# A change to a kernel

A Trainium2 kernel in raw Bass. Each change is traced through the code before it is run; then its result is given, and at the end why.

## The inputs

From the reference program:

~~~python
D_MODEL = 1024
BATCH = 1
SEQ = 1024
DEPTH = 1
DEC_BATCH = 1
DEC_SEQ = 512
PAST_LEN = 128
D_S5 = D_MODEL // 2
S5_GROUP = 16
S5_GROUPS = D_S5 // S5_GROUP
S5_STATE = 64
N_DIR = 2
D_CONV = D_MODEL // 2
CONV_WIDTH = 3
N_MEM = 256
XATTN_HEADS = 4
XATTN_HEAD_DIM = D_MODEL // XATTN_HEADS
D_FF = -(-8 * D_MODEL // (3 * 256)) * 256
N_GATES = 2
D_IN = D_S5 + 3 * D_CONV + N_GATES * D_MODEL
EPS = 1e-6
DT_MIN = 1e-3
DT_MAX = 1e-1
kernel_name = "hybrid_s5_shortconv_memxattn_encoder"
~~~

The reference program's inputs, by name, type and shape:

~~~text
x_prompt: float32 [1, 1024, 1024]
x_sample: float32 [1, 512, 1024]
mem_prompt: float32 [1, 256, 1024]
mem_sample: float32 [1, 256, 1024]
norm_mix_g: float32 [1, 1024]
w_in: float32 [1, 1024, 4096]
b_gate: float32 [1, 2048]
s5_a_re: float32 [1, 2, 32, 64]
s5_a_im: float32 [1, 2, 32, 64]
s5_log_dt: float32 [1, 2, 32]
s5_b_re: float32 [1, 2, 32, 64, 16]
s5_b_im: float32 [1, 2, 32, 64, 16]
s5_c_re: float32 [1, 2, 32, 16, 64]
s5_c_im: float32 [1, 2, 32, 16, 64]
s5_d: float32 [1, 512]
w_glu_a: float32 [1, 512, 1024]
w_glu_b: float32 [1, 512, 1024]
conv_w: float32 [1, 3, 512]
w_conv_out: float32 [1, 512, 1024]
w_o: float32 [1, 1024, 1024]
norm_xattn_g: float32 [1, 1024]
norm_mem_g: float32 [1, 1024]
w_q: float32 [1, 1024, 1024]
w_kv: float32 [1, 1024, 2048]
w_xo: float32 [1, 1024, 1024]
norm_ffn_g: float32 [1, 1024]
w_gate_up: float32 [1, 1024, 5632]
w_down: float32 [1, 2816, 1024]
norm_final_g: float32 [1024]
~~~

## The kernel

This version passes the check below. Parts that the changes do not touch are left out, as marked.

~~~python
import math
import concourse.bass as bass
from concourse import mybir
F32 = mybir.dt.float32
F32R = mybir.dt.float32r
I32 = mybir.dt.int32
ALU = mybir.AluOpType
ACT = mybir.ActivationFunctionType
AX = mybir.AxisListType
P = 128
D = 1024
KT = D // P
T_PROMPT, T_SAMPLE = 1024, 512
T = T_PROMPT + T_SAMPLE
BLK = 512
NB = T // BLK
# ... lines 17 to 22 left out
FT = DFF // P
# ... lines 24 to 34 left out
SLOTW = 1024
RING = 6
STAGES = [("kv", 16, 1), ("u", 4, 3), ("conv", 12, 3), ("co", 4, 6), ("gate", 16, 3), ("glu", 8, 6),
# ... lines 38 to 45 left out
CHUNKS = FT // 2
GRP, HB = T // 2, T // 4
RINGF, RAWS = 6, 3
G_STEPS = FT
G_ENTRIES, G_RAWS = 7 * FT + 4 * CHUNKS, 6 * CHUNKS
PAIR0 = 14
# ... lines 52 to 61 left out
class Count:
    def __init__(self, sem):
        self.sem, self.n, self.raised = sem, 0, 0
    def up(self, ins, k=1):
# ... lines 66 to 75 left out
def build(nc, io, scratch):
# ... lines 77 to 119 left out
    NT0 = at("NT0", 86, [BLK])
# ... lines 121 to 133 left out
    TT = at("TT", 60.5, [2, BLK])
# ... lines 135 to 144 left out
    TG = at("TG", 72.5, [2, BLK])
# ... lines 146 to 155 left out
    NT = at("NT", 88, [BLK])
# ... lines 157 to 161 left out
    PT = at("PT", 72, [2, 2, BLK])
    QL = at("QL", 80, [2, 2, BLK])
# ... lines 164 to 170 left out
    EH = [low(f"EH{n}", kb, [BLK], F32R) for n, kb in enumerate(RINGS)]
    EL = [low(f"EL{n}", kb + 2, [BLK], F32R) for n, kb in enumerate(RINGS)]
    SW = [at(f"SW{n}", 48 + 2 * n, [BLK]) for n in range(4)]
    UP1, UP2 = at("UP1", 56, [HB]), at("UP2", 57.5, [HB])
    RAW = [at(f"RAW{n}", 60 + 4 * n, [SLOTW]) for n in range(RAWS)]
# ... lines 176 to 184 left out
    PS = [nc.alloc_psum_tensor(f"bank{i}", [P, BLK], F32) for i in range(8)]
    sem = {}
    def S(name):
        if name not in sem:
            sem[name] = nc.alloc_semaphore(name)
        return sem[name]
    raw = [S("raw_even"), S("raw_odd")]
    whi, wlo = S("weights_hi"), S("weights_lo")
    res, evac = S("results"), S("evacuated")
    def loop(eng, times):
        return eng.Fori(0, times)
    block = nc.Block()
    block.__enter__()
    def zcols(b):
        return slice(b * BLK + (b == 2), (b + 1) * BLK + (b == 2))
    def blk(b):
        return slice(b * BLK, (b + 1) * BLK)
# ... lines 202 to 211 left out
    def raw_count(r, i):
        return 16 * (r // RAWS + 1) + 32 * i
    def operand(kind, rg, ru):
        gate, up = RAW[rg % RAWS], RAW[ru % RAWS]
        return (gate[:, 0:BLK], SW[1][:], gate[:, BLK:], SW[2][:], SW[0][:], up[:, BLK:], SW[3][:])[kind]
    def down_operand(m, rd):
        return RAW[(rd + m // 2) % RAWS][:, m % 2 * BLK:(m % 2 + 1) * BLK]
# ... lines 219 to 224 left out
    def _(sp):
        def weights(n, parity, i=0):
            if not (isinstance(i, int) and n + 2 * i < 2):
                sp.wait_ge(wlo, n - 1 + 2 * i)
            sp.dma_start(WR[:, parity, :], tile_of(io["W_all"], n + 2 * i)).then_inc(raw[parity], 16)
# ... lines 230 to 323 left out
        with loop(nc.sync, 8) as i:
            for par in range(2):
                weights(SLOT0["gate"] + par + 2, par, i)
# ... lines 327 to 359 left out
            sp.dma_start(XR[:, k, :], io["xT"][k]).then_inc(S(f"xr_in{k}"), 16)
        def wo(i, more_x):
            for par in range(2):
                weights(SLOT0["wo"] + par + 2, par, i)
                if more_x:
                    sp.wait_ge(evac, RES0["wo"] + NB * (par + 1) + 2 * NB * i)
                    sp.dma_start(XR[:, par, :], tile_of(io["xT"], 2 * i + par + 2)).then_inc(S(f"xr_in{par}"), 16)
        with loop(nc.sync, 3) as i:
            wo(i, True)
        wo(3, False)
        def queries(i):
            for par in range(2):
                weights(SLOT0["q"] + par + 2, par, i)
                sp.wait_ge(evac, RES0["q"] + NB * (par + 1) + 2 * NB * i)
                sp.dma_start(tile_of(Q_d, 2 * i + par), QS[:, par, :]).then_inc(S(f"q_stored{par}"), 16)
        def load_memory(h):
            sp.dma_start(KL[:, h % 2], K_d[2 * h:2 * h + 2].rearrange("e p m -> p e m")
                         ).then_inc(S(f"memory_in{h % 2}"), 16)
            sp.dma_start(VL[:, h % 2], VV_d[2 * h:2 * h + 2].rearrange("e p m d -> p e m d")
                         ).then_inc(S(f"memory_in{h % 2}"), 16)
        def load_queries(n):
            h, b = divmod(n, NB)
            sp.dma_start(QL[:, n % 2], Q_d[2 * h:2 * h + 2, :, blk(b)].rearrange("e p t -> p e t")
                         ).then_inc(S(f"queries_in{n % 2}"), 16)
        queries(0)
        for par in range(2):
            sp.wait_ge(S(f"kv_stored{par}"), 128)
            sp.wait_ge(S(f"q_stored{par}"), 16)
        for n in range(2):
            load_memory(n)
        sp.wait_ge(S("rms"), 2 * NB)
        for n in range(2):
            load_queries(n)
        with nc.sync.Fori(1, 4) as i:
            queries(i)
        for par in range(2):
            sp.wait_ge(S(f"q_stored{par}"), 64)
        for n in range(2, HEADS * NB):
            h, b = divmod(n, NB)
            sp.wait_ge(S("scores"), 2 * (n - 1))
            load_queries(n)
            if b == 0 and h >= 2:
                sp.wait_ge(S("att_out"), 2 * NB * (h - 1))
                load_memory(h)
# ... lines 404 to 412 stand in the diff
        f0 = SLOT0["ffn"]
        for g in range(2):
            r, n = G_RAWS * g, G_ENTRIES * g
# ... lines 416 to 433 stand in the diff
                    if g == 0:
                        sp.wait_ge(S("y_first"), k + 2)
                    elif k >= POOL_TILES:
                        sp.wait_ge(S("y_out"), (KT - POOL_TILES) * b + k + 2 - POOL_TILES)
                    else:
                        sp.wait_ge(S("y_out_pool"), POOL_TILES * (b + 1))
                    sp.dma_start(io["yT"][k:k + 2, :, gcol(g, b)].rearrange("k p t -> p k t"),
                                 HR[:, k:k + 2, gcol(g, b)]).then_inc(S("out_stored"), 16)
        sp.wait_ge(S("out_stored"), 16 * 2 * KT)
    @block.gpsimd
    def _(pool):
        step = Count(S("pool_step"))
        def then(ins):
            step.up(ins)
            pool.wait_ge(step.sem, step.n)
        def tt(out, a, b, op):
            then(nc.gpsimd.tensor_tensor(out, a, b, op))
        then(nc.gpsimd.memset(ACC[:], 0.0))
        with loop(nc.gpsimd, 4) as i:
            for par in range(2):
                n = 2 * i + par
                pool.wait_ge(S("x_sq"), n + 1)
                pool.wait_ge(S("x_acc"), n)
                nc.gpsimd.tensor_tensor(ACC[:], ACC[:], SQ[:, par, :], ALU.add).then_inc(S("x_acc"), 1)
        pool.wait_ge(S("consts_in"), 7 * 16)
        pool.wait_ge(S("params_made"), 1)
        pool.wait_ge(S("rms"), NB)
        AR, AI, CR, CI, CIS = (PA[:, j, :] for j in (3, 4, 5, 6, 7))
        T1, T2 = TX[:, 0:GD], TX[:, GD:2 * GD]
        plus, minus = sgn[:, 0:1], sgn[:, 1:2]
        step.up(nc.gpsimd.memset(PR[:, 0, :], 1.0))
        then(nc.gpsimd.memset(PI[:, 0, :], 0.0))
        for k in range(1, NPOW):
            tt(T1, PR[:, k - 1, :], AR, ALU.mult)
            tt(T2, PI[:, k - 1, :], AI, ALU.mult)
            tt(PR[:, k, :], T1, T2, ALU.subtract)
            tt(T1, PR[:, k - 1, :], AI, ALU.mult)
            tt(T2, PI[:, k - 1, :], AR, ALU.mult)
            tt(PI[:, k, :], T1, T2, ALU.add)
        for out, src, n, sign, down in ((PVR, PR, C, 1.0, 0), (PVI, PI, C, plus, 0),
                                        (PWR, PR, NPOW, minus, 1), (PWI, PI, NPOW, -1.0, 1)):
            for d in range(2):
                a = src[:, 0:n, d * GROUPS:(d + 1) * GROUPS]
# ... lines 477 to 481 left out
        for d in range(2):
            if d:
                pool.wait_ge(S("bb_stored"), 16)
            for dst, src in ((BX, "BX"), (BY, "BY"), (CX, "CX"), (CY, "CY")):
                pool.dma_start(dst[:], io[src][d]).then_inc(S("bc_in"), 16)
            pool.wait_ge(S("bc_in"), 64 * (d + 1))
            cr, ci = (a[:, d * GROUPS:(d + 1) * GROUPS].unsqueeze(2).to_broadcast([P, GROUPS, GP])
                      for a in (CR, CIS))
            bt = TX[:, 0:GROUPS * GP].rearrange("p (g q) -> p g q", q=GP)
            tt(bt, BY[:], ci, ALU.mult)
            tt(BBX[:], BX[:], cr, ALU.mult)
            tt(BBX[:], BBX[:], bt, ALU.add)
            tt(bt, BX[:], ci, ALU.mult)
            tt(BBY[:], BY[:], cr, ALU.mult)
            tt(BBY[:], BBY[:], bt, ALU.subtract)
            pool.dma_start(BB_d[d], BBX[:]).then_inc(S("bb_stored"), 16)
            with loop(nc.gpsimd, 4) as i:
                step.enter(i, 8)
                for par in range(2):
                    g0 = 8 * i + 4 * par
                    made = 16 * d + 4 * i + 2 * par
                    def powers(a, n):
                        a = a[:, 0:n, bass.ds(d * GROUPS + g0, 4)]
                        return a.rearrange("p k g -> p g k").unsqueeze(3).to_broadcast([P, 4, n, GP])
                    def values(a, n):
                        return a[:, bass.ds(g0, 4), :].unsqueeze(2).to_broadcast([P, 4, n, GP])
                    def cut(a, n):
                        return a[:, 0:4 * n * GP].rearrange("p (g k q) -> p g k q", g=4, q=GP)
                    v, w = cut(TB[:, par, :], C), cut(TC[:, par, :], NPOW)
                    pool.wait_ge(S(f"tables_stored{par}"), 32 * (4 * d + i))
                    tt(v, values(BBX, C), powers(PVR, C), ALU.mult)
                    tt(cut(TX, C), values(BBY, C), powers(PVI, C), ALU.mult)
                    nc.gpsimd.tensor_tensor(v, v, cut(TX, C), ALU.add).then_inc(S("tables_made"), 1)
                    pool.wait_ge(S("tables_made"), made + 1)
                    pool.dma_start(V_d[:, bass.ds(g0, 4), d, :],
                                   TB[:, par, 0:4 * P].rearrange("p (g c) -> p g c", g=4)
                                   ).then_inc(S(f"tables_stored{par}"), 16)
                    tt(w, values(CX, NPOW), powers(PWR, NPOW), ALU.mult)
                    tt(cut(TX, NPOW), values(CY, NPOW), powers(PWI, NPOW), ALU.mult)
                    nc.gpsimd.tensor_tensor(w, w, cut(TX, NPOW), ALU.add).then_inc(S("tables_made"), 1)
                    pool.wait_ge(S("tables_made"), made + 2)
                    pool.dma_start(W_d[:, bass.ds(g0, 4), NPOW * GP * d:NPOW * GP * (d + 1)],
                                   TC[:, par, :].rearrange("p (g c) -> p g c", g=4)
                                   ).then_inc(S(f"tables_stored{par}"), 16)
                step.leave(4)
        with loop(nc.gpsimd, 4) as i:
            for b in range(2):
# ... lines 529 to 534 stand in the diff
            for k in range(POOL_TILES):
                h = HR[:, k, gcol(1, b)]
                nc.gpsimd.tensor_tensor(h, h, RB[:, gcol(1, b)], ALU.mult).then_inc(S("y_out_pool"), 1)
    @block.tensor
    def _(pe):
        def product(out, w, x, first, last, onto=False):
            pe_mm = nc.tensor.matmul
            pe_mm(out, w[1], x[0], start=first, stop=False, skip_group_check=onto)
            pe_mm(out, w[0], x[1], start=False, stop=False, skip_group_check=onto)
            return pe_mm(out, w[0], x[0], start=False, stop=last, skip_group_check=onto)
        def wts(par, c):
            return WHI[:, par, c * P:(c + 1) * P], WLO[:, par, c * P:(c + 1) * P]
        def xin(k, b):
            return XN[:, 0, k, blk(b)], XN[:, 1, k, blk(b)]
        def dense(q, i, each, par, tiles, ins):
            for r, (cols, b) in enumerate((t, b) for t in tiles for b in range(NB)):
                pe.wait_ge(evac, q + r - RING + 1 + each * i)
                for k, c in enumerate(cols):
                    last = product(bank(q + r)[:], wts(par, c), ins(k, b), k == 0, k == len(cols) - 1)
                last.then_inc(res, 1)
        def last_pair(name, norm):
            q = RES0[name] + NB * (KT - 2)
            pe.wait_ge(wlo, SLOT0[name] + KT - 1)
            dense(q, 0, 0, 0, K8, xin)
            q += NB
            pe.wait_ge(wlo, SLOT0[name] + KT)
            for k in range(KT):
                for b in range(NB):
                    if k == 0:
                        pe.wait_ge(evac, q + b - RING + 1)
                    last = product(bank(q + b)[:], wts(1, k), xin(k, b), k == 0, k == KT - 1)
                    if k == KT - 1:
                        last.then_inc(res, 1)
                if k < KT - 1:
                    last.then_inc(S("xn_free"), 1)
        def slots(name, times, tiles, ins, first=0):
            per = NB * len(tiles)
            with nc.tensor.Fori(first, times) as i:
                for par in range(2):
                    pe.wait_ge(wlo, SLOT0[name] + par + 1 + 2 * i)
                    dense(RES0[name] + per * par, i, 2 * per, par, tiles, ins)
        K8 = [list(range(KT))]
        K4 = [list(range(HT)), list(range(HT, 2 * HT))]
        def first_pair(name, ready, norm=None):
# ... lines 579 to 587 left out
            if norm is not None:
# ... lines 589 to 591 left out
            for b in range(NB):
# ... lines 593 to 596 left out
                if norm is not None and b == 0:
# ... lines 598 to 610 left out
        def sums(norm, acc, blocks=range(NB)):
            if norm:
                pe.wait_ge(S("squares_added"), KT * norm)
# ... lines 614 to 630 left out
        def value(half, j):
            par = j % 2
            pe.wait_ge(wlo, KT + 4 * half + j + 1)
            for m in range(M2 // P):
                rows = slice(m * P, (m + 1) * P)
                for kk in range(2):
                    k, cols = 2 * j + kk, slice(kk * BLK, (kk + 1) * BLK)
# ... lines 638 to 651 left out
        with nc.tensor.Fori(2, 4) as i:
# ... lines 653 to 669 left out
        pe.wait_ge(evac, RES0["gate"])
# ... lines 671 to 706 left out
        with nc.tensor.Fori(1, 8) as i:
# ... lines 708 to 711 left out
        slots("gate", 8, K8, xin)
        pe.wait_ge(evac, RES0["glu"])
        pe.wait_ge(S("scan"), SCAN_STEPS * 5)
        def s5b(i):
            for par in range(2):
                q = 2 * i + par
                pe.wait_ge(S(f"s5b_in{par}"), 32 * (i + 1))
                for g in range(QUAD):
# ... lines 720 to 724 left out
                    for c0, n, slot in ((0, NCP, 0), (NCP, NCS, SLOT_S)):
                        o = out[:, c0:c0 + n]
                        nc.tensor.matmul(o, ML[par][:, g, :], u[:, c0:c0 + n], start=True, stop=False)
                        for d in (1, 0):
                            h = H[:, slot:slot + n, bass.ds(d * GROUPS + QUAD * q + g, 1)].rearrange("p s o -> p (s o)")
# ... lines 730 to 734 left out
        with nc.tensor.Fori(1, 4) as i:
# ... lines 736 to 745 left out
        def scores(n):
            h, b = divmod(n, NB)
            par, mem = n % 2, slice(b * BLK // T_PROMPT * NMEM, (b * BLK // T_PROMPT + 1) * NMEM)
# ... lines 749 to 768 left out
        def weighted(n):
# ... lines 770 to 773 left out
            for e in range(2):
                for m in range(2):
                    last = nc.tensor.matmul(PS[6 + e][:], VL[:, h % 2, e, 2 * (b * BLK // T_PROMPT) + m, :],
# ... lines 777 to 791 left out
        def ffn_step(n, p, s, g, first=False):
            for j, (bk, op) in enumerate(PRODUCTS):
                pe.wait_ge(S("entry_lo"), n + j + 1)
# ... lines 795 to 813 left out
        def down(n, p, d):
            for m in range(4):
                pe.wait_ge(S("entry_lo"), n + m + 1)
                for k in range(2):
                    if m == 0:
                        pe.wait_ge(S("act_lo"), 4 * d + 2 * k + 2)
                    for r in range(4):
                        used = 4 * m + r - 3
                        if k == 0 and not (isinstance(d, int) and 16 * d + used <= 0):
                            pe.wait_ge(S("down_added"), 16 * d + used)
# ... lines 824 to 833 left out
        for g in range(2):
            n, s, d = G_ENTRIES * g, G_STEPS * g, CHUNKS * g
            ffn_step(n, 0, s, g, first=True)
            ffn_step(n + 7, 1, s + 1, g)
            def pair(i):
                ffn_step(n + PAIR0 + 18 * i, 2, s + 2 + 2 * i, g)
                if isinstance(i, int) and i == 0:
                    pe.wait_ge(S("rms"), NB * 3 + 2 * g)
                down(n + PAIR0 + 7 + 18 * i, 3, d + i)
                ffn_step(n + PAIR0 + 11 + 18 * i, 1, s + 3 + 2 * i, g)
            if g:
                final_sums(0)
            pair(0)
            with nc.tensor.Fori(1, CHUNKS - 2) as i:
                pair(i)
            pair(CHUNKS - 2)
            down(n + G_ENTRIES - 4, 2, d + CHUNKS - 1)
        final_sums(1)
    @block.scalar
    def _(act):
        def copy(out, in_, scale=1.0):
            return nc.scalar.activation(out, in_, ACT.Copy, scale=scale)
        def hi(m, q, i=0, each=0, di=1):
            par = m % 2
            act.wait_ge(raw[par], 16 * (m // 2 + 1) + 16 * di * i)
# ... lines 859 to 868 left out
        act.wait_ge(raw[0], 16)
# ... lines 870 to 886 left out
        act.wait_ge(raw[1], 16)
# ... lines 888 to 896 left out
        with nc.scalar.Fori(1, 4) as i:
# ... lines 898 to 954 left out
        with nc.scalar.Fori(1, 8) as i:
            s5a(i)
        def gate(i):
            for par in range(2):
                hi_pair("gate", i, NB, par)
# ... lines 960 to 962 left out
                for b in range(NB):
                    n = NB * par + b
                    act.wait_ge(evac, RES0["gate"] + n + 1 + 2 * NB * i)
# ... lines 966 to 969 left out
        with loop(nc.scalar, 8) as i:
            gate(i)
# ... lines 972 to 990 left out
        def residual(name, norm):
            def pair(i):
                for par in range(2):
                    j = 2 * i + par
                    hi_pair(name, i, NB, par)
                    act.wait_ge(evac, RES0[name] + NB * (par + 1) + 2 * NB * i)
                    if not isinstance(i, int):
                        act.wait_ge(S("squares_added"), KT * (norm - 1) + j - 1)
                        apart()
                    nc.scalar.activation(SQ2[:, par, :], one(HR, j), ACT.Square).then_inc(S("squares"), 1)
            pair(0)
            with nc.scalar.Fori(1, 3) as i:
                pair(i)
# ... lines 1004 to 1007 left out
        def square(norm, k, made, out):
            act.wait_ge(evac, made)
            if k >= 2:
                act.wait_ge(S("squares_added"), KT * (norm - 1) + k - 1)
# ... lines 1012 to 1028 left out
        with nc.scalar.Fori(1, 4) as i:
# ... lines 1030 to 1058 left out
        def next_hi(kind, n, p, s, rg, ru, i):
            if kind in (0, 2):
                act.wait_ge(S(f"raw{rg % RAWS}"), raw_count(rg, i))
            elif kind == 5:
                act.wait_ge(S(f"raw{ru % RAWS}"), raw_count(ru, i))
            else:
                act.wait_ge(S("combined"), 4 * s + {1: 2, 3: 3, 4: 1, 6: 4}[kind])
            entry_hi(n, p, operand(kind, rg, ru))
        def down_hi(m, n, p, rd, i):
            act.wait_ge(S(f"raw{(rd + m // 2) % RAWS}"), raw_count(rd + m // 2, i))
# ... lines 1069 to 1072 left out
        def ffn_step(n, p, s, odd, rg, ru, follow, rd, ng, nu, i, fresh=False, head=False):
            for j in range(7):
# ... lines 1075 to 1084 left out
                if j == 0:
                    next_hi(6, n + 6, q, s, rg, ru, i)
# ... lines 1087 to 1090 left out
                elif ng is not None:
# ... lines 1092 to 1108 left out
        def final_square(g, k, out):
            act.wait_ge(S("down_added"), 16 * (CHUNKS * (g + 1) - 1) + 2 * (k + 1))
# ... lines 1111 to 1122 left out
        for kind in range(1):
            next_hi(kind, kind, kind, 0, 0, 1, 0)
# ... lines 1125 to 1140 left out
        for g in range(2):
            n, s, d, r = G_ENTRIES * g, G_STEPS * g, CHUNKS * g, G_RAWS * g
# ... lines 1143 to 1146 left out
            def pair(i, last=False):
                q = r + 4 if not isinstance(i, int) else r + 4 + 6 * i
                ii = 0 if isinstance(i, int) else i
                ffn_step(n + PAIR0 + 18 * i, 2, s + 2 + 2 * i, 0, q, q + 1, "D", q + 2, q + 4, q + 5, ii)
                down(n + PAIR0 + 7 + 18 * i, 3, s + 3 + 2 * i, d + i, q + 4, q + 5, ii)
                if not last:
                    ffn_step(n + PAIR0 + 11 + 18 * i, 1, s + 3 + 2 * i, 1, q + 4, q + 5, "S", None, q + 6, q + 7, ii)
                else:
                    ffn_step(n + PAIR0 + 11 + 18 * i, 1, s + 3 + 2 * i, 1, q + 4, q + 5, "D", q + 6,
                         q + 8 if g == 0 else None, q + 9, 0)
            if g:
                final_roots(0)
            pair(0)
            with nc.scalar.Fori(1, CHUNKS - 2) as i:
                pair(i)
            pair(CHUNKS - 2, last=True)
            act_hi(s + G_STEPS - 1, 1, 0)
            act_hi(s + G_STEPS - 1, 1, 1)
            if g == 0:
                m0 = n + G_ENTRIES + 2
                x_hi(1, 0)
                for m in range(4):
                    act.wait_ge(S("down_made"), 16 * (d + CHUNKS - 1) + 4 * m + 4)
                    next_hi(2 + m, m0 + m, (2 + m) % RINGF, s + G_STEPS, r + G_RAWS, r + G_RAWS + 1, 0)
# ... lines 1171 to 1183 left out
    def _(dve):
        step = Count(S("vector_step"))
        def then(ins):
            step.up(ins)
            dve.wait_ge(step.sem, step.n)
        V = nc.vector
        def tt(out, a, b, op):
            then(V.tensor_tensor(out, a, b, op))
        def ts(out, a, s1, s2, op0, op1=None):
            then(V.tensor_scalar(out, a, s1, s2, op0, op1) if op1 is not None
                 else V.tensor_scalar(out, a, s1, None, op0))
        def lo(m, di_i=0):
            par = m % 2
            dve.wait_ge(whi, m + 1 + di_i)
            V.tensor_tensor(WLO[:, par, :], WR[:, par, :], WHI[:, par, :].bitcast(F32), ALU.subtract
                            ).then_inc(wlo, 1)
        def rest(out, full, part):
            return V.tensor_tensor(out, full, part.bitcast(F32), ALU.subtract)
        def newton(r, total, scratch):
            t = scratch[:, 0:r.shape[-1]]
            tt(t, r, r, ALU.mult)
            then(V.scalar_tensor_tensor(out=t, in0=total, scalar=D * EPS, in1=t, op0=ALU.add, op1=ALU.mult))
            ts(t, t, -0.5 / D, 1.5, ALU.mult, ALU.add)
# ... lines 1207 to 1213 left out
        def exp_range(x):
            ts(X12, x, 0.5, -87.0, ALU.mult, ALU.max)
            ts(X12, X12, 88.0, None, ALU.min)
            ts(X13, X12, LOG2E, ROUND + 127.0, ALU.mult, ALU.add)
            ts(X14, X13, -(ROUND + 127.0), None, ALU.add)
            then(V.scalar_tensor_tensor(out=X12, in0=X14, scalar=-LN2_HI, in1=X12, op0=ALU.mult, op1=ALU.add))
            then(V.scalar_tensor_tensor(out=X12, in0=X14, scalar=-LN2_LO, in1=X12, op0=ALU.mult, op1=ALU.add))
            ts(X13.bitcast(I32), X13.bitcast(I32), 23, None, ALU.logical_shift_left)
        def exp_series(out):
            terms = 9
            ts(X15, X12, 1.0 / math.factorial(terms), None, ALU.mult)
            for n in range(terms - 1, 0, -1):
                then(V.scalar_tensor_tensor(out=X15, in0=X15, scalar=1.0 / math.factorial(n), in1=X12,
                                            op0=ALU.add, op1=ALU.mult))
            then(V.scalar_tensor_tensor(out=X15, in0=X15, scalar=1.0, in1=X13, op0=ALU.add, op1=ALU.mult))
            tt(out, X15, X15, ALU.mult)
        def parameters(part):
# ... lines 1231 to 1235 left out
            elif part == 2:
                tt(AR, A_RE, DT, ALU.mult)
                tt(AI, A_IM, DT, ALU.mult)
                ts(X11, AI, 1.0 / (2 * math.pi), ROUND, ALU.mult, ALU.add)
                ts(X11, X11, -ROUND, None, ALU.add)
                for turn in TWO_PI:
                    then(V.scalar_tensor_tensor(out=AI, in0=X11, scalar=-turn, in1=AI, op0=ALU.mult, op1=ALU.add))
# ... lines 1243 to 1249 left out
            elif part == 5:
                dve.wait_ge(S("sines"), 2)
                tt(X10, X10, X10, ALU.mult)
                ts(X10, X10, -2.0, 1.0, ALU.mult, ALU.add)
                tt(AR, E, X10, ALU.mult)
                tt(AI, E, X9, ALU.mult)
                ts(X11, AR, -1.0, None, ALU.add)
                tt(X12, A_RE, A_RE, ALU.mult)
                tt(X13, A_IM, A_IM, ALU.mult)
                tt(X12, X12, X13, ALU.add)
                then(V.reciprocal(X12, X12))
            elif part == 6:
                tt(X13, X11, A_RE, ALU.mult)
                tt(X14, AI, A_IM, ALU.mult)
                tt(X13, X13, X14, ALU.add)
# ... lines 1265 to 1267 left out
                tt(X13, X13, X14, ALU.subtract)
# ... lines 1269 to 1273 left out
        for k in range(KT):
            dve.wait_ge(S("mem_hi"), k + 1)
            V.scalar_tensor_tensor(out=MN[:, 1, k, :], in0=MEM[:, k, :], scalar=gains[:, 1, k:k + 1],
                                   in1=MN[:, 0, k, :].bitcast(F32), op0=ALU.mult, op1=ALU.subtract
# ... lines 1278 to 1281 left out
            V.tensor_tensor(MACC[:], MACC[:], MSQ[:, k % 2, :], ALU.add).then_inc(S("mem_acc"), 1)
# ... lines 1283 to 1288 left out
        def x_tile(i, par):
            n = 2 * i + par
            dve.wait_ge(S("x_hi"), n + 1)
            V.scalar_tensor_tensor(out=one(XN[:, 1], n), in0=XS[:, par, :], scalar=gains[:, 0, bass.ds(n, 1)],
                                   in1=one(XN[:, 0], n).bitcast(F32), op0=ALU.mult, op1=ALU.subtract
# ... lines 1294 to 1311 left out
        with V.Fori(2, 4) as i:
# ... lines 1313 to 1347 left out
        for col in (0, T_PROMPT + 1, T + 2):
            step.up(V.memset(Z[:, col:col + 1], 0.0))
        dve.wait_ge(step.sem, step.n)
        with loop(V, 2) as i:
            step.enter(i, 2)
            for jj in range(2):
# ... lines 1354 to 1361 left out
                for b in range(NB):
# ... lines 1363 to 1365 left out
                    V.tensor_tensor(Z[:, b * BLK + 1 + (b == 2):(b + 1) * BLK + 1 + (b == 2)], TT[:, b % 2, :],
# ... lines 1367 to 1371 left out
                for w, z in ((0, 0), (2, 2)):
                    then(V.scalar_tensor_tensor(out=XC[:], in0=Z[:, z:z + T + 1], scalar=tap[:, w:w + 1],
                                                in1=XC[:], op0=ALU.mult, op1=ALU.add)) if w == 0 else \
                        V.scalar_tensor_tensor(out=XC[:], in0=Z[:, z:z + T + 1], scalar=tap[:, w:w + 1],
                                               in1=XC[:], op0=ALU.mult, op1=ALU.add).then_inc(S("conv"), 1)
# ... lines 1377 to 1413 left out
        for slot in (0, SLOT_S):
            then(V.memset(H[:, slot, :], 0.0))
        def s5a(i):
            for par in range(2):
# ... lines 1418 to 1423 left out
                V.tensor_tensor(lag0, lag0, DM[0:GP, bass.ds(2 * it, 2), :], ALU.add).then_inc(S("lags_staged"), 1)
# ... lines 1425 to 1437 left out
        def advance(slot, both):
# ... lines 1439 to 1445 left out
            nxt = seqs(H, slot + 1)
            scan.up(V.tensor_tensor(S1[:, 0:n, :], seqs(H, slot), wide(LR), ALU.mult))
            real = scan.n
            scan.up(V.tensor_tensor(S2[0:half, 0:n, :], seqs(H, slot, half, P), wide(LI, half, P), ALU.mult))
            scan.up(V.tensor_tensor(S2[half:P, 0:n, :], seqs(H, slot, 0, half), wide(LI, 0, half), ALU.mult))
            dve.wait_ge(scan.sem, real)
            scan.up(V.tensor_tensor(nxt, nxt, S1[:, 0:n, :], ALU.add))
            dve.wait_ge(scan.sem, scan.n)
            scan.up(V.tensor_tensor(nxt, nxt, S2[:, 0:n, :], ALU.add))
            dve.wait_ge(scan.sem, scan.n)
        def gates(i, both, slot, steps):
            for par in range(2):
                lo(SLOT0["gate"] + par + 1, 2 * i)
                for b in range(NB):
                    n = NB * par + b
                    src = take(RES0["gate"] + n, i, 2 * NB)
# ... lines 1462 to 1464 left out
                for s in range(steps[par]):
                    advance(slot + steps[0] * par + s, both is not False)
        gates(0, "first", 0, (8, 8))
        with V.Fori(1, 4) as i:
# ... lines 1469 to 1471 left out
        with V.Fori(4, 7) as i:
# ... lines 1473 to 1477 left out
        for k in range(HT):
            dve.wait_ge(S("y_hi"), k + 1)
            V.tensor_tensor(YHL[:, 1, k].rearrange("p (c t) -> p c t", t=C),
                            YL[:, k].rearrange("p t c -> p c t"),
                            YHL[:, 0, k].rearrange("p (c t) -> p c t", t=C).bitcast(F32), ALU.subtract
                            ).then_inc(S("y_lo"), 1)
        with loop(V, 4) as i:
            step.enter(i, 2 * NB)
            for par in range(2):
# ... lines 1487 to 1497 left out
                for b in range(NB):
# ... lines 1499 to 1506 left out
                    V.tensor_tensor(SB[:, blk(b)], SB[:, blk(b)], G2L[:, par, blk(b)], ALU.add
# ... lines 1508 to 1512 left out
        def add_squares(norm, k, sq):
            dve.wait_ge(S("squares"), KT * (norm - 1) + k + 1)
            dve.wait_ge(S("squares_added"), KT * (norm - 1) + k)
            V.tensor_tensor(ACC2[:], ACC2[:], sq, ALU.add).then_inc(S("squares_added"), 1)
        def residual(name, norm, first):
            def pair(i):
                for par in range(2):
                    j = 2 * i + par
                    lo(SLOT0[name] + par + 1, 2 * i)
                    if first:
                        dve.wait_ge(S(f"xr_in{par}"), 16 * (i + 1))
                    for b in range(NB):
                        src = take(RES0[name] + NB * par + b, i, 2 * NB)
                        h = one(HR, j)[:, blk(b)]
                        V.tensor_tensor(h, src, XR[:, par, blk(b)] if first else h, ALU.add).then_inc(evac, 1)
                    if par or not isinstance(i, int):
                        add_squares(norm, j - 1, SQ2[:, 1 - par, :])
            then(V.memset(ACC2[:], 0.0))
            pair(0)
            with V.Fori(1, 3) as i:
                pair(i)
            def last(j):
                for b in range(NB):
# ... lines 1536 to 1539 left out
                    V.tensor_tensor(h, src, XR[:, j % 2, blk(b)] if first else h, ALU.add).then_inc(evac, 1)
            def split(k):
                dve.wait_ge(S("hn_hi"), KT * (norm - 1) + k + 1)
                V.scalar_tensor_tensor(out=XN[:, 1, k, :], in0=HR[:, k, :], scalar=gains[:, norm + 1, k:k + 1],
                                       in1=XN[:, 0, k, :].bitcast(F32), op0=ALU.mult, op1=ALU.subtract
# ... lines 1545 to 1568 left out
        with V.Fori(1, 4) as i:
# ... lines 1570 to 1575 left out
                dve.wait_ge(S("scores"), 2 * n + half + 1)
                lts = slice(2 * half, 2 * half + 2)
                then(V.reduce_max(smx[:, par, lts], PS[2 * par + half][:].rearrange("p (l m) -> p l m", l=2), AX.X))
                V.tensor_scalar(snm[:, par, lts], smx[:, par, lts], -SCALE, None, ALU.mult).then_inc(S("maxima"), 1)
        def probs(n):
            par = n % 2
            dve.wait_ge(S("exps"), 4 * (n + 1))
            then(V.reciprocal(sri[:, par, :], ssm[:, par, :]))
            for lt in range(4):
                V.tensor_scalar(PB[:, par, lt, :], PB[:, par, lt, :], sri[:, par, lt:lt + 1], None, ALU.mult
                                ).then_inc(S("probs"), 1)
        for n in range(2):
            maxima(n)
            probs(n)
        for n in range(HEADS * NB):
            h, b = divmod(n, NB)
            dve.wait_ge(S("p_turned"), 2 * n + 1)
            if n >= 2:
                dve.wait_ge(S("att_out"), 2 * (n - 1))
            V.tensor_copy(PT[:, n % 2, 0, :], PS[4][:]).then_inc(S("pt_staged"), 1)
            if n + 2 < HEADS * NB:
                maxima(n + 2)
            for e in range(2):
                dve.wait_ge(S("o_hi"), 2 * n + e + 1)
                V.tensor_tensor(XN[:, 1, 2 * h + e, blk(b)], PS[6 + e][:], XN[:, 0, 2 * h + e, blk(b)].bitcast(F32),
                                ALU.subtract).then_inc(S("o_lo"), 1)
            if n + 2 < HEADS * NB:
                probs(n + 2)
        then(V.memset(ACC2[:], 0.0))
        def xo_pair(i):
            for par in range(2):
                j = 2 * i + par
                if not (isinstance(i, int) and i == 3 and par):
                    lo(SLOT0["xo"] + par + 1, 2 * i)
                for b in range(NB):
                    h = one(HR, j)[:, blk(b)]
                    V.tensor_tensor(h, take(RES0["xo"] + NB * par + b, i, 2 * NB), h, ALU.add).then_inc(evac, 1)
                if par or not (isinstance(i, int) and i == 0):
                    add_squares(2, j - 1, SQ2[:, 1 - par, :])
        xo_pair(0)
        with V.Fori(1, 3) as i:
            xo_pair(i)
        xo_pair(3)
        add_squares(2, KT - 1, SQ2[:, 1, :])
# ... lines 1620 to 1643 stand in the diff
            dve.wait_ge(*made)
            V.tensor_tensor(out[:], PS[bk][:, 0:HB], kept[:], ALU.add).then_inc(S("summed"), 1)
        def gated(s, b):
            dve.wait_ge(S("silu"), 2 * s + b + 1)
            dve.wait_ge(S("summed"), 5 * s + (4, 3)[b])
            up, gate = (UP1, UP2)[b], (SG1, SG2)[b]
            V.tensor_tensor(up[:], up[:], gate[:], ALU.mult).then_inc(S("acts"), 1)
        def gated_lo(s, kk, b):
            dve.wait_ge(S("act_hi"), 2 * s + b + 1)
            rest(AF[:, 1, kk, acol(b)], (UP1, UP2)[b][:], AF[:, 0, kk, acol(b)]).then_inc(S("act_lo"), 1)
        def ffn_step(n, p, s, odd, rg, ru, follow, rd, ng, nu, i, fresh=False, head=False):
            for j in range(7):
                if j == 1:
                    with_first(U2T, 1, S1T, (S("first_kept"), s + 1), j, s)
                if j == 3:
                    with_first(U3T, 1, S1T, (S("first_kept"), s + 1), j, s)
                if j == 4:
                    if not (isinstance(s, int) and s == 0):
                        dve.wait_ge(S("act_lo"), 2 * s)
                    with_first(UP2, 2, U3T, (S("summed"), 5 * s + 2), j, s)
                if j == 5:
                    with_first(UP1, 3, U3T, (S("summed"), 5 * s + 2), j, s)
                if j == 6:
                    with_first(G2T, 2, U2T, (S("summed"), 5 * s + 1), j, s)
                q = (p + 6 + j) % RINGF
                if j == 0:
                    next_lo(6, n + 6, q, s, rg, ru, i)
                elif follow == "S":
                    next_lo(j - 1, n + 6 + j, q, s + 1, ng, nu, i)
                elif j < 5:
                    entry_lo(n + 6 + j, q, down_operand(j - 1, rd))
                elif ng is not None:
                    next_lo(j - 5, n + 6 + j, q, s + 1, ng, nu, i)
                if j in (1, 2) and not fresh:
                    gated(s - 1, j - 1)
                if j == 3 and not fresh:
                    gated_lo(s - 1, 1 - odd, 0)
                    gated_lo(s - 1, 1 - odd, 1)
                if head:
                    final_add(0, j, FS)
        def down_add(d, g, m):
            for r in range(4):
                dve.wait_ge(S("down_made"), 16 * d + 4 * m + r + 1)
                h = HR[:, 2 * m + r // 2, gcol(g, r % 2)]
                V.tensor_tensor(h, PS[4 + r][:, 0:HB], h, ALU.add).then_inc(S("down_added"), 1)
        def down(n, p, s, d, g, ng, nu, i):
            for m in range(4):
                down_add(d, g, m)
                next_lo(2 + m, n + 6 + m, (p + 6 + m) % RINGF, s, ng, nu, i)
        def normed(g, out, half, b):
            for a in range(HT):
                k = half * HT + a
                last = V.scalar_tensor_tensor(out=XF[out][:, a, :], in0=HR[:, k, gcol(g, b)],
                                              scalar=gains[:, 3, k:k + 1], in1=RB[:, gcol(g, b)],
                                              op0=ALU.mult, op1=ALU.mult)
            return last
        def xf(j):
            return XF[j][:]
        def x_lo(g, j):
            dve.wait_ge(S("x_high"), 7 * g + j + 1)
            V.tensor_tensor(XL[j][:], xf(j), XH[j][:].bitcast(F32), ALU.subtract).then_inc(S("x_ready"), 1)
        def final_add(g, k, sq):
            dve.wait_ge(S("final_squares"), KT * g + k + 1)
            dve.wait_ge(S("final_added"), KT * g + k)
            V.tensor_tensor(FA[:], FA[:], sq[:], ALU.add).then_inc(S("final_added"), 1)
        def final_reciprocals(g):
            for b in range(2):
                dve.wait_ge(S("root"), NB * 3 + 2 * g + b + 1)
                newton(RB[:, gcol(g, b)], sums_bank(b)[:, 0:HB], NT).then_inc(S("rms"), 1)
                dve.wait_ge(S("rms"), NB * 3 + 2 * g + b + 1)
        def norm_reciprocal(b):
            dve.wait_ge(S("root"), NB * 2 + b + 1)
# ... lines 1716 to 1723 stand in the diff
        then(normed(0, T3, 0, 1))
        tt(xf(T1), xf(T3), xf(B11), ALU.subtract)
        x_lo(0, 0)
        then(normed(0, B22, 1, 1))
        entry_lo(1, 1, operand(1, 0, 1))
        entry_lo(2, 2, operand(2, 0, 1))
        V.tensor_tensor(xf(T2), xf(B22), xf(T1), ALU.subtract).then_inc(S("x_made"), 1)
        normed(0, B21, 1, 0).then_inc(S("x_made"), 1)
        dve.wait_ge(S("x_made"), 3)
        tt(xf(T4), xf(B21), xf(T2), ALU.subtract)
        x_lo(0, 1)
        x_lo(0, 2)
        V.tensor_tensor(xf(T3), xf(B22), xf(T3), ALU.subtract).then_inc(S("x_made"), 1)
        entry_lo(3, 3, operand(3, 0, 1))
        x_lo(0, 3)
        entry_lo(4, 4, operand(4, 0, 1))
        x_lo(0, 4)
        entry_lo(5, 5, operand(5, 0, 1))
        x_lo(0, 5)
        x_lo(0, 6)
        norm_reciprocal(2)
        for g in range(2):
            n, s, d, r = G_ENTRIES * g, G_STEPS * g, CHUNKS * g, G_RAWS * g
            if g:
                then(V.memset(FA[:], 0.0))
            ffn_step(n, 0, s, 0, r, r + 1, "S", None, r + 2, r + 3, 0, fresh=True, head=g == 1)
            if g:
                final_add(0, KT - 1, FS)
            ffn_step(n + 7, 1, s + 1, 1, r + 2, r + 3, "S", None, r + 4, r + 5, 0)
            def pair(i, last=False):
                q = r + 4 if not isinstance(i, int) else r + 4 + 6 * i
                ii = 0 if isinstance(i, int) else i
                ffn_step(n + PAIR0 + 18 * i, 2, s + 2 + 2 * i, 0, q, q + 1, "D", q + 2, q + 4, q + 5, ii)
                if last and g:
                    for k in range(KT):
                        h = HR[:, k, 0:GRP]
                        V.scalar_tensor_tensor(out=h, in0=h, scalar=gains[:, 4, k:k + 1], in1=RB[:, 0:GRP],
                                               op0=ALU.mult, op1=ALU.mult).then_inc(S("y_first"), 1)
                down(n + PAIR0 + 7 + 18 * i, 3, s + 3 + 2 * i, d + i, g, q + 4, q + 5, ii)
                if not last:
                    ffn_step(n + PAIR0 + 11 + 18 * i, 1, s + 3 + 2 * i, 1, q + 4, q + 5, "S", None, q + 6, q + 7, ii)
                else:
                    ffn_step(n + PAIR0 + 11 + 18 * i, 1, s + 3 + 2 * i, 1, q + 4, q + 5, "D", q + 6,
                         q + 8 if g == 0 else None, q + 9, 0)
            if g:
                final_reciprocals(0)
            pair(0)
            with V.Fori(1, CHUNKS - 2) as i:
                pair(i)
            pair(CHUNKS - 2, last=True)
            f, dl = s + G_STEPS - 1, d + CHUNKS - 1
# ... lines 1775 to 1778 left out
            if g == 0:
                ng, nu, n2 = r + G_RAWS, r + G_RAWS + 1, n + G_ENTRIES
                normed(1, B11, 0, 0).then_inc(S("x_made"), 1)
                then(normed(1, T3, 0, 1))
                tt(xf(T1), xf(T3), xf(B11), ALU.subtract)
# ... lines 1784 to 1789 left out
                V.tensor_tensor(xf(T2), xf(B22), xf(T1), ALU.subtract).then_inc(S("x_made"), 1)
                normed(1, B21, 1, 0).then_inc(S("x_made"), 1)
                dve.wait_ge(S("x_made"), 7)
                tt(xf(T4), xf(B21), xf(T2), ALU.subtract)
# ... lines 1794 to 1797 left out
                V.tensor_tensor(xf(T3), xf(B22), xf(T3), ALU.subtract).then_inc(S("x_made"), 1)
# ... lines 1799 to 1803 left out
        for m in range(4):
            down_add(2 * CHUNKS - 1, 1, m)
# ... lines 1806 to 1819 left out
def kernel(**inputs):
# ... lines 1821 to 1828 left out
    values = a["w_kv"][0][:, D:].reshape(4, 2, P, 2, BLK).transpose(3, 0, 2, 1, 4).reshape(KT, P, SLOTW)
# ... lines 1830 to 1835 left out
    down = a["w_down"][0].reshape(CHUNKS, 2, P, 2, 4, P).transpose(0, 3, 2, 4, 1, 5).reshape(CHUNKS, 2, P, SLOTW)
    ffn = []
    for c in range(CHUNKS):
# ... lines 1839 to 1870 left out
    for name, v in arrays.items():
        arrays[name] = np.ascontiguousarray(v)
        io[name] = nc.dram_tensor(name, v.shape, F32, kind="ExternalInput").ap()
    io["yT"] = nc.dram_tensor("yT", (KT, P, T), F32, kind="ExternalOutput").ap()
# ... lines 1875 to 1882 left out
~~~

## The check

Each version is built for the chip and then run in the instruction-level simulator with its race detector on. The run must end, and the outputs must be finite and agree with the reference within bounds. A version can fail by a data race, a semaphore race, a deadlock, NaN or inf, wrong values, a read of memory that it has not written, or a refusal by the build. The simulator fills memory that was never written with NaN and refuses most reads of bytes that still belong to an earlier tile. The race detector takes semaphore waits and drains, with what follows from them, as order. Queue order serves between TensorE's matmuls and transposes, except in the row-tile case below; on another engine it does not order a compute instruction's write after an earlier compute instruction's read, whatever the distance. It also counts as data races, when nothing orders them, two engines on one PSUM bank and 32-partition quadrant, reads included; two matmuls from different row tiles of one tiling mode into one bank and quadrant; and two Pool instructions in which different Q7 cores both read or both write the same 16 partitions, the cores being counted from each operand's start partition. A wait on an engine's compute instruction covers its earlier compute instructions. Most reads of SBUF or PSUM bytes last written under another tensor's name are refused, padding included.

## Change 1, to the kernel above

~~~diff
--- before.py
+++ after.py
@@ -404,9 +404,11 @@
         with loop(nc.sync, 3) as i:
             for par in range(2):
                 weights(SLOT0["xo"] + par + 2, par, i)
-        def raw_load(r, slot, used):
+        def raw_load(r, slot, used, steps=None):
             if used is not None:
                 sp.wait_ge(S("entry_lo"), used)
+            if steps is not None:
+                sp.wait_ge(S("combined"), 4 * steps)
             src = io["W_all"][slot] if isinstance(slot, int) else tile_of(io["W_all"], slot)
             sp.dma_start(RAW[r % RAWS][:], src).then_inc(S(f"raw{r % RAWS}"), 16)
         sp.wait_ge(S("o_lo"), 2 * HEADS * NB)
@@ -416,18 +418,18 @@
             raw_load(r, f0, n - 5 if g else None)
             raw_load(r + 1, f0 + 1, n - 2 if g else None)
             raw_load(r + 2, f0 + 2, n if g else None)
-            raw_load(r + 3, f0 + 3, n + 3)
+            raw_load(r + 3, f0 + 3, n + 3, G_STEPS * g + 1)
             def pair(i):
                 raw_load(r + 4, f0 + 6 + 6 * i, n + 7 + 18 * i)
-                raw_load(r + 5, f0 + 7 + 6 * i, n + 10 + 18 * i)
+                raw_load(r + 5, f0 + 7 + 6 * i, n + 10 + 18 * i, G_STEPS * g + 2 + 2 * i)
                 raw_load(r + 6, f0 + 4 + 6 * i, n + 13 + 18 * i)
-                raw_load(r + 7, f0 + 5 + 6 * i, n + PAIR0 + 3 + 18 * i)
+                raw_load(r + 7, f0 + 5 + 6 * i, n + PAIR0 + 3 + 18 * i, G_STEPS * g + 3 + 2 * i)
                 raw_load(r + 8, f0 + 8 + 6 * i, n + PAIR0 + 6 + 18 * i)
                 raw_load(r + 9, f0 + 9 + 6 * i, n + PAIR0 + 9 + 18 * i)
             with nc.sync.Fori(0, CHUNKS - 1) as i:
                 pair(i)
             raw_load(r + G_RAWS - 2, f0 + G_RAWS - 2, n + G_ENTRIES - 11)
-            raw_load(r + G_RAWS - 1, f0 + G_RAWS - 1, n + G_ENTRIES - 8)
+            raw_load(r + G_RAWS - 1, f0 + G_RAWS - 1, n + G_ENTRIES - 8, G_STEPS * (g + 1))
         for g in range(2):
             for b in range(2):
                 for k in range(0, KT, 2):
@@ -529,6 +531,28 @@
                 pool.wait_ge(S(f"glu_in{b}"), 48 * (i + 1))
                 nc.gpsimd.tensor_tensor(G2L[:, b, :], G2L[:, b, :], COL[:, b, :], ALU.mult
                                         ).then_inc(S("gated_conv"), 1)
+        def combine(s, rg, ru, i, read):
+            gate, up = RAW[rg % RAWS], RAW[ru % RAWS]
+            pool.wait_ge(S(f"raw{ru % RAWS}"), raw_count(ru, i))
+            if read is not None:
+                pool.wait_ge(S("entry_lo"), read)
+            nc.gpsimd.tensor_tensor(SW[0][:], up[:, 0:BLK], up[:, BLK:], ALU.add).then_inc(S("combined"), 1)
+            pool.wait_ge(S(f"raw{rg % RAWS}"), raw_count(rg, i))
+            pool.wait_ge(S("combined"), 4 * s + 1)
+            nc.gpsimd.tensor_tensor(SW[1][:], SW[0][:], gate[:, 0:BLK], ALU.subtract).then_inc(S("combined"), 1)
+            nc.gpsimd.tensor_tensor(SW[2][:], gate[:, 0:BLK], up[:, 0:BLK], ALU.subtract).then_inc(S("combined"), 1)
+            pool.wait_ge(S("combined"), 4 * s + 2)
+            nc.gpsimd.tensor_tensor(SW[3][:], gate[:, BLK:], SW[1][:], ALU.subtract).then_inc(S("combined"), 1)
+        pool.wait_ge(S("squares_added"), 2 * KT)
+        for g in range(2):
+            n, s, r = G_ENTRIES * g, G_STEPS * g, G_RAWS * g
+            combine(s, r, r + 1, 0, n - 4 if g else None)
+            combine(s + 1, r + 2, r + 3, 0, n + 7)
+            def pair(i):
+                combine(s + 2 + 2 * i, r + 4, r + 5, i, n + PAIR0 + 18 * i)
+                combine(s + 3 + 2 * i, r + 8, r + 9, i, n + PAIR0 + 7 + 18 * i)
+            with nc.gpsimd.Fori(0, CHUNKS - 1) as i:
+                pair(i)
         pool.wait_ge(S("gained"), POOL_TILES)
         for b in range(2):
             pool.wait_ge(S("rms"), NB * 3 + 2 + b + 1)
@@ -1620,24 +1644,7 @@
         def entry_lo(n, p, src):
             dve.wait_ge(S("entry_hi"), n + 1)
             V.tensor_tensor(EL[p][:], src, EH[p][:].bitcast(F32), ALU.subtract).then_inc(S("entry_lo"), 1)
-        def combine_two(s, rg, ru, i):
-            gate, up = RAW[rg % RAWS], RAW[ru % RAWS]
-            dve.wait_ge(S(f"raw{ru % RAWS}"), raw_count(ru, i))
-            V.tensor_tensor(SW[0][:], up[:, 0:BLK], up[:, BLK:], ALU.add).then_inc(S("combined"), 1)
-            dve.wait_ge(S(f"raw{rg % RAWS}"), raw_count(rg, i))
-            dve.wait_ge(S("combined"), 4 * s + 1)
-            V.tensor_tensor(SW[1][:], SW[0][:], gate[:, 0:BLK], ALU.subtract).then_inc(S("combined"), 1)
-        def combine_rest(s, rg, ru):
-            gate, up = RAW[rg % RAWS], RAW[ru % RAWS]
-            V.tensor_tensor(SW[2][:], gate[:, 0:BLK], up[:, 0:BLK], ALU.subtract).then_inc(S("combined"), 1)
-            dve.wait_ge(S("combined"), 4 * s + 2)
-            V.tensor_tensor(SW[3][:], gate[:, BLK:], SW[1][:], ALU.subtract).then_inc(S("combined"), 1)
         def next_lo(kind, n, p, s, rg, ru, i):
-            if kind == 1:
-                dve.wait_ge(S("entry_lo"), n - 1)
-                combine_two(s, rg, ru, i)
-            if kind == 2:
-                combine_rest(s, rg, ru)
             entry_lo(n, p, operand(kind, rg, ru))
         def with_first(out, bk, kept, made, j, s):
             dve.wait_ge(S("products"), 7 * s + j + 1)
@@ -1716,8 +1723,6 @@
             newton(RB[:, blk(b)], sums_bank(b)[:], NT).then_inc(S("rms"), 1)
             dve.wait_ge(S("rms"), NB * 2 + b + 1)
         next_lo(0, 0, 0, 0, 0, 1, 0)
-        combine_two(0, 0, 1, 0)
-        combine_rest(0, 0, 1)
         norm_reciprocal(0)
         norm_reciprocal(1)
         normed(0, B11, 0, 0).then_inc(S("x_made"), 1)
~~~

### Trace

1. Hunks, in order.
- H1: `raw_load` gains `steps`, an SP wait `combined >= 4*steps` before the DMA into `RAW[r % 3]`.
- H2: that wait is given to loads r+3, r+5, r+7 and r+65 (FT=22 from D_FF 2816, CHUNKS=11, G_STEPS=22, G_ENTRIES=198, G_RAWS=66).
- H3: Pool gains `combine`: reads `RAW`, writes `SW[0..3]`, waits on `raw*`, `entry_lo`, `combined`, and once on `squares_added >= 16`.
- H4: DVE loses `combine_two`, `combine_rest`, and the wait `entry_lo >= n-1` in `next_lo`.
- H5: DVE loses the step-0 combine calls.

2. Legality. All Pool operands are fp32 SBUF tensors, `[P, 512]` slices with no partition slicing. By the Trainium skill, GPSIMD Engine Reference, core k serves partitions 16k..16k+15, so each core touches its own partitions. No PSUM operand, no new buffer.

3. Entry numbering for g=0, from the PE loop. Step 0: entries 0-6; step 1: 7-13; pair(i): even step 2+2i at 14+18i..20+18i, down at 21+18i..24+18i, odd step 3+2i at 25+18i..31+18i. Last pair i=9: odd step 21 at 187..193, final down 194..197. Kind k of a step is entry start+k. `operand`: SW1 kind 1, SW2 kind 3, SW0 kind 4, SW3 kind 6. `entry_lo` counts one per entry, and entry n first waits `entry_hi >= n+1`, so `entry_lo >= e+1` covers both the ACT and DVE reads of entry e.

4. Can Pool overwrite SW while the previous step still reads it? The last SW reader of a step is entry start+6, needing `entry_lo >= start+7`.
- Step 1: read=7, step 0 ends at entry 6. Met.
- Step 2+2i: read=14+18i; the previous step ends at 13 (i=0) or 31+18(i-1)=13+18i. Met.
- Step 3+2i: read=21+18i; the even step ends at 20+18i. Met.
- g=1 step 22: read=198-4=194, step 21 ends at 193. Met.
The SW reuse closes on `pool.wait_ge(S("entry_lo"), read)`.

5. Readers of SW. ACT's `next_hi` waits `combined >= 4s+{2,3,1,4}`; Pool raises the count in the order SW0, SW1, SW2, SW3, which matches. DVE's `entry_lo` inherits it through `entry_hi`. The removed wait `entry_lo >= n-1` guarded only the combine's writes, and step 4 shows its replacement. `combined` now has Pool as its only printed incrementer.

6. Pool against itself. SW1 reads SW0 after `combined >= 4s+1`; SW3 reads SW1 after `>= 4s+2`. The next combine's SW0 write follows `entry_lo >= read`, which follows ACT's wait on `4s+4`, so all four earlier Pool instructions are complete.

7. Do the raw slots and counts match? SP pair(i) order: r+4 (slot 1), r+5 (slot 2), r+6 (0), r+7 (1), r+8 (2), r+9 (0). Even step uses gate r+4, up r+5; down r+6, r+7; odd step gate r+8, up r+9. ACT passes `q+4, q+5` with q=r+4: the same. `raw_count(4,i)=32+32i`: slot 1 loads are r+1 (16), r+4 (32), r+7 (48), next r+4 (64). `raw_count(5,i)=32+32i`: slot 2 loads r+2, r+5 (32), r+8 (48). `raw_count(8,i)=48+32i`, `raw_count(9,i)=64+32i`: slot 0 loads r, r+3 (32), r+6 (48), r+9 (64). For g=1, r=66: `raw_count(66,0)=368`, the 23rd load of slot 0. Consistent.

8. Can a DMA overwrite RAW while Pool still reads it? Pool reads gate in SW1, SW2, SW3 and up in SW0, SW2.
- r+3 (slot 0, gate of step 0): `combined >= 4`. Covered.
- r+4 (slot 1): i=0 holds up of step 0, `entry_lo >= 7` implies `combined >= 4`; later it holds down data, unread by Pool.
- r+5 (slot 2): gate of step 1+2i, waits 4(2+2i), all of that step.
- r+6 (slot 0): up of step 1+2i; `entry_lo >= 13+18i` includes kind 3 (entry 10+18i), so `combined >= 4s+3`, the last read of up.
- r+7 (slot 1): gate of step 2+2i, waits 4(3+2i). Covered.
- r+8 (slot 2): up of the even step; `entry_lo >= 20+18i` includes kind 3 at 17+18i.
- r+9 (slot 0): held down data r+6.
- r+64 (slot 1): held down data r+7. r+65 (slot 2): gate of step 21, waits 88.
- g=1 load r (slot 0): up of step 21, `entry_lo >= 193` includes entry 190. Loads r+1, r+2 replace down data.
Every Pool read precedes the overwriting DMA.

9. Can two loads be in flight on one raw semaphore? The next load of a slot waits on values that follow Pool's or ACT's wait for the previous load (step 8), so each awaited multiple of 16 has one source.

10. Deadlock? Step 1: needs r+2, r+3 (`entry_lo >= 3`, `combined >= 4`) and `entry_lo >= 7`. Entry 6 is issued at j=0 of step 0, entry 7 (kind 0) at j=1, entry 8 (needs combined 6) at j=2, after entry 6's `entry_lo`. Step 2: r+5 needs `entry_lo >= 10`, combined 8; entry 13 at j=0 of step 1 gives 14; entry 15 waits afterwards. Step 3+2i: needs r+9, issued after `entry_lo >= 23+18i`, the down entries 21, 22, which need only r+6; entry 26 (kind 1) comes at j=6, later. r+7 needs combined 4(3+2i), from the even step already combined. Step 22: g=1 load r+1 waits `entry_lo >= 196`; entries 194-197 need r+64, r+65 and precede entry 199. Totals: 44 combines, 176. ACT's order in its ffn_step is partly left out; the printed branches mirror DVE's. No cycle appears.

11. First write of SW (48-56 KiB), which reuses earlier bytes. Pool's first SW0 write follows `raw1 >= 16`, whose load follows SP's `o_lo >= 24`, and `squares_added >= 16`. That count is reached by `add_squares(2, KT - 1, ...)`, the DVE instruction just before the old combine position; it covers earlier DVE work and, through `squares` and `take`, ACT's squares and the xo matmuls. Between it and the old combine stood `next_lo(0, ...)`, which waited `entry_hi >= 1`; Pool lacks that order. The tensors formerly at 48-56 KiB and ACT lines 1125-1140 are left out. Printed neighbours `UP1` (56), `RAW` (60-72), `PT` (72) do not overlap.

12. Pool's earlier `gated_conv` loop belongs to the glu stage; the later `gained` wait follows all combines. Neither depends on a combine in reverse.

13. Weighing. No printed line shows a race, miscount or cycle, and the arithmetic is the same fp32 add and subtract. The riskiest new access is Pool's first write of `SW[0]`, closed by `pool.wait_ge(S("squares_added"), 2 * KT)` as far as the printed lines go. The forecast is a pass.

Verdict before the run: it passes the check (chance of passing: 77 in 100).

### Result

The version passed the check. It also gave the right result on a Trainium2 chip.

## Why change 1 passed

A near version failed with a data race:

~~~text
RaceCondition: Single-core race (core 0)
READ(SQ2_126) without proper synchronization with prior op WRITE(SW3_173) which is Pool instruction #241, but this READ is only synchronized with Pool instructions through #237.
Prior Instruction I-1514 :  PL TensorTensor wait:S[combined]>=2 out=[dt.float32@SW3_173_set:[[512, 128], [1, 512]]] in=[dt.float32@RAW0_176_set+512:[[1024, 128], [1, 512]], dt.float32@SW1_171_set:[[512, 128], [1, 512]]] op=AluOpType.subtract  update:S[combined]++1
[cut]
~~~

From that version to this one:

~~~diff
--- before.py
+++ after.py
@@ -544,4 +544,5 @@
             pool.wait_ge(S("combined"), 4 * s + 2)
             nc.gpsimd.tensor_tensor(SW[3][:], gate[:, BLK:], SW[1][:], ALU.subtract).then_inc(S("combined"), 1)
+        pool.wait_ge(S("squares_added"), 2 * KT)
         for g in range(2):
             n, s, r = G_ENTRIES * g, G_STEPS * g, G_RAWS * g
~~~

The easiest place to break was the first `combine`, where Pool writes `SW[0]` to `SW[3]` over bytes that an earlier stage used. The near version's message shows that `SW3` shares bytes with `SQ2`; the place of `SQ2` is not printed.

The write it names, I-1514, is `SW[3] = gate[:, BLK:] - SW[1]` with `combined>=2`, so step 0. The reader is cut from the message. The only printed reader of `SQ2` is `add_squares` on DVE; which of its calls raced is not shown.

Without the added line, Pool's first combine waits only on `raw1`, `raw0` and `combined`. Those loads follow SP's `o_lo` wait, which is met before the `xo` stage squares anything, and the `wlo` waits of the `xo` weight loads. The last of these, `SLOT0["xo"] + 6`, is met by the first `lo` of `xo_pair(2)`, ahead of the `add_squares` calls for k = 3 to 7. No printed line then orders those `SQ2` reads with the `SW3` write.

The rule comes from the check and the message: two engines on the same bytes, one of them writing, need a semaphore wait between them. `pool.wait_ge(S("squares_added"), 2 * KT)` supplies it. The last call, `add_squares(2, KT - 1, SQ2[:, 1, :])`, waits for 15 and raises the count to 16, and the wait covers DVE's earlier instructions too.

In the kernel before the change, the `SW` writes ran on DVE after `next_lo(0, ...)`. There DVE's own waits carried the order: `add_squares(2, KT - 1, ...)` waits for 15, and the `combined` waits ahead of the `SW3` write cover that last `add_squares` too.

The `steps` waits keep each `RAW` reload behind Pool's reads of the gate; a version without them is not shown.

The trace in hindsight. The forecast was right. Step 11 decided it: it tied `squares_added >= 16` to the last `add_squares`, and step 13 named that wait as the closing line. Step 13 pointed at `SW[0]`; the near version's race was on `SW3` against `SQ2`, an overlap the trace could not see.

One phrase in step 11 is false: "the DVE instruction just before the old combine position". The `entry_lo` of `next_lo(0, ...)` stood between them. The counts in steps 3, 4, 7, 8 and 10 recount correctly.

Steps 10, 11 and 12 rested partly on left-out lines. The pass settles them for this run: no cycle, and Pool's missing `entry_hi` order exposed no race.

To carry over. When the first write of a reused SBUF region moves to another engine, find the last reader of those bytes under their earlier name and check that the new engine waits on that reader's semaphore count. Then recheck each DMA that reloads the moved instruction's inputs.
